# A change to a kernel

A Trainium2 kernel in Tile. Each change is traced through the code before it is run; then its result is given, and at the end why.

## The inputs

From the reference program:

~~~python
D_MODEL = 1024
BATCH = 1
SEQ = 512
DEPTH = 2
HEAD_DIM = 64
N_HEADS = D_MODEL // HEAD_DIM
D_MIX = N_HEADS * HEAD_DIM
GLA_HEADS = N_HEADS // 4
NSA_HEADS = N_HEADS // 2
NSA_KV_HEADS = NSA_HEADS // 4
RET_HEADS = N_HEADS - GLA_HEADS - NSA_HEADS
GLA_W = GLA_HEADS * HEAD_DIM
NSA_W = NSA_HEADS * HEAD_DIM
NSA_KV_W = NSA_KV_HEADS * HEAD_DIM
RET_W = RET_HEADS * HEAD_DIM
GLA_LOWRANK = 16
GLA_TAU = 16.0
CHUNK = 64
CMP_LEN = 32
CMP_STRIDE = 16
CMP_HIDDEN = 128
SLC_LEN = 64
SLC_TOPK = 16
WINDOW = 512
Q_BLOCK = 128
ROPE_THETA = 10000.0
D_FF = 2816
FFN_HALF = 0.5
NORM_EPS = 1e-6
NEG_INF = -1e30
FORCED_SCORE = 1e4
N_ADA = 9
IN_SIZES = (GLA_W, GLA_W, GLA_W, GLA_W, GLA_LOWRANK,
            NSA_W, NSA_KV_W, NSA_KV_W, NSA_KV_W, NSA_KV_W, NSA_KV_W, NSA_KV_W, 3 * NSA_HEADS,
            RET_W, RET_W, RET_W, RET_W)
IN_W = sum(IN_SIZES)
IN_SPLITS = tuple(int(s) for s in np.cumsum(IN_SIZES)[:-1])
kernel_name = 'hybrid_gla_nsa_retnet_macaron_adaln'
def setup_inputs(seed: int = 0) -> dict:
    key = jax.random.key(seed)
    ks = jax.random.split(key, 23)
    f32 = jnp.float32
    def nrm(k, shape, scale):
        return jax.random.normal(k, shape, f32) * scale
    L, D = DEPTH, D_MODEL
    cmp_in = CMP_LEN * HEAD_DIM
    return {
        'x': nrm(ks[0], (BATCH, SEQ, D), 1.0),
        'c': nrm(ks[1], (BATCH, D), 1.0),
        'w_ada': nrm(ks[2], (L, D, N_ADA * D), 0.5 * D ** -0.5),
        'b_ada': nrm(ks[3], (L, N_ADA * D), 0.02),
        'norm_g': 1.0 + nrm(ks[4], (L, 3, D), 0.05),
        'ffn1_in': nrm(ks[5], (L, D, 2 * D_FF), D ** -0.5),
        'ffn1_out': nrm(ks[6], (L, D_FF, D), D_FF ** -0.5),
        'w_in': nrm(ks[7], (L, D, IN_W), D ** -0.5),
        'gla_a2': nrm(ks[8], (L, GLA_LOWRANK, GLA_W), GLA_LOWRANK ** -0.5),
        'gla_a_bias': nrm(ks[9], (L, GLA_W), 0.1),
        'gla_norm_g': 1.0 + nrm(ks[10], (L, HEAD_DIM), 0.05),
        'nsa_pe_k': nrm(ks[11], (L, CMP_LEN, HEAD_DIM), 0.1),
        'nsa_pe_v': nrm(ks[12], (L, CMP_LEN, HEAD_DIM), 0.1),
        'nsa_w1_k': nrm(ks[13], (L, cmp_in, CMP_HIDDEN), cmp_in ** -0.5),
        'nsa_w2_k': nrm(ks[14], (L, CMP_HIDDEN, HEAD_DIM), CMP_HIDDEN ** -0.5),
        'nsa_w1_v': nrm(ks[15], (L, cmp_in, CMP_HIDDEN), cmp_in ** -0.5),
        'nsa_w2_v': nrm(ks[16], (L, CMP_HIDDEN, HEAD_DIM), CMP_HIDDEN ** -0.5),
        'nsa_gate_bias': nrm(ks[17], (L, 3 * NSA_HEADS), 0.1),
        'ret_norm_g': 1.0 + nrm(ks[18], (L, HEAD_DIM), 0.05),
        'w_out': nrm(ks[19], (L, D_MIX, D), D_MIX ** -0.5),
        'ffn2_in': nrm(ks[20], (L, D, 2 * D_FF), D ** -0.5),
        'ffn2_out': nrm(ks[21], (L, D_FF, D), D_FF ** -0.5),
        'final_norm_g': 1.0 + nrm(ks[22], (D,), 0.05),
    }
def setup_inputs(seed=0):
    import zlib
    import numpy as np
    out = dict(_drawn_inputs(seed))
    spreads = {}
    factors = {'gla_a_bias': 8.0,
     'gla_norm_g': 7.096,
     'nsa_pe_k': 8.0,
     'nsa_pe_v': 6.659,
     'nsa_w1_k': 3.261,
     'nsa_w2_k': 3.159,
     'nsa_gate_bias': 8.0,
     'ret_norm_g': 7.678}
    for name, (base, spread) in spreads.items():
        noise = np.random.default_rng([zlib.crc32(name.encode()), seed]).standard_normal(out[name].shape)
        drawn = base * np.exp(spread * noise) if base else spread * noise
        out[name] = jnp.asarray(drawn.astype(out[name].dtype))
    for name, factor in factors.items():
        out[name] = (out[name] * factor).astype(out[name].dtype)
    return out
~~~

## The kernel

This version passes the check below. Parts that the changes do not touch are left out, as marked.

~~~python
import numpy as np
from contextlib import ExitStack
import concourse.bass as bass
import concourse.tile as tile
from concourse import mybir
F32 = mybir.dt.float32
F32R = mybir.dt.float32r
BF16 = mybir.dt.bfloat16
U32 = mybir.dt.uint32
AF = mybir.ActivationFunctionType
ALU = mybir.AluOpType
AX = mybir.AxisListType
PSUM = bass.MemoryType.PSUM
L, D, T, F = 2, 1024, 512, 2816
KC = D // 128
FC = F // 128
FH = FC // 2
NADA = 9
FIRST = 4
EPS = 1e-6
NEG = -1e30
N_CMP = 31
OFF = dict(zip(
# ... lines 24 to 26 left out
def _cols(name, start, n):
    return np.arange(OFF[name] + start, OFF[name] + start + n)
T_UNITS = (
# ... lines 30 to 38 left out
N_UNITS = [("gv", _cols("g_v", 0, 256)), ("gg", _cols("g_g", 0, 256)),
           ("rg", _cols("r_g", 0, 256)), ("rv", _cols("r_v", 0, 256))]
X_COLS = np.concatenate([_cols("n_vs", 0, 128), _cols("n_vw", 0, 128), _cols("n_gate", 0, 24),
                         _cols("g_lr", 0, 16), _cols("n_kc", 0, 128)])
NX = 296
NXK = len(X_COLS)
W_OUT_LIN = np.concatenate([np.arange(0, 256), np.arange(768, 1024)])
W_OUT_NSA = np.concatenate(
# ... lines 47 to 55 left out
    ident = np.eye(128, dtype=f)
# ... lines 57 to 60 left out
    hp = 2 * np.arange(2)[None, :] + (p // 64)[:, None]
# ... lines 62 to 79 left out
def _kfirst(a):
    k, n = a.shape
    return a.reshape(k // 128, 128, n).transpose(1, 0, 2).reshape(128, -1)
# ... lines 83 to 104 left out
    for key, rows in (("wol", W_OUT_LIN), ("won", W_OUT_NSA)):
# ... lines 106 to 113 left out
    w1 = np.stack([nsa_w1_k, nsa_w1_v], 1)
# ... lines 115 to 120 left out
class Weights:
    AHEAD_DMA = 5
    AHEAD_SPLIT = 2
    def __init__(self, nc, pool, bufs_raw, bufs):
        self.nc, self.pool, self.br, self.b = nc, pool, bufs_raw, bufs
        self.units, self.raw, self.hl = [], {}, {}
        self.nd = self.ns = 0
    def add(self, ap, width, split=True):
        self.units.append((ap, width, split))
        return len(self.units) - 1
    def dma_to(self, i):
        while self.nd < len(self.units) and self.nd <= i:
            ap, w, _ = self.units[self.nd]
            t = self.pool.tile([128, D], F32, name="wraw", tag="wraw", bufs=self.br)
            dst = t[:, :w] if len(ap.shape) == 2 else t[:, :w].rearrange("p (i n) -> p i n", n=ap.shape[2])
            self.nc.sync.dma_start(dst, ap)
            self.raw[self.nd] = t
            self.nd += 1
    def split_to(self, i):
        while self.ns < len(self.units) and self.ns <= i:
            j = self.ns
            self.dma_to(j)
            _, w, split = self.units[j]
            r = self.raw.pop(j)
            if split:
                h = self.pool.tile([128, D], F32R, name="whi", tag="whi", bufs=self.b)
                lo = self.pool.tile([128, D], F32R, name="wlo", tag="wlo", bufs=self.b)
                self.nc.scalar.activation(h[:, :w], r[:, :w], AF.Copy)
                (self.nc.gpsimd if j < KC else self.nc.vector).tensor_tensor(lo[:, :w], r[:, :w], h[:, :w].bitcast(F32),
                                                                            op=ALU.subtract)
                self.hl[j] = (h[:, :w], lo[:, :w])
            else:
                self.hl[j] = r[:, :w]
            self.ns += 1
    def advance(self, i):
        n = 1 if i < KC - 1 else self.AHEAD_SPLIT
        self.split_to(i + n)
        self.dma_to(i + (n if n == 1 else self.AHEAD_DMA))
    def use(self, i):
        self.advance(i)
        return self.hl.pop(i)
class Build:
    def __init__(self, tc, a, out, dbg=None, layers=L, stop=None):
        self.tc, self.nc, self.a, self.out, self.dbg = tc, tc.nc, a, out, dbg or (lambda *k: None)
        self.layers, self.stop = layers, stop
        self.bgq = []
        self.nbank = 0
        self.sql = {}
    def bg(self, n=1):
        for _ in range(n):
            if self.bgq:
                self.bgq.pop(0)()
    def pt(self, shape, tag="t", name=None):
        return self.psum.tile(shape, F32, name=name or tag, tag=tag, bufs={"mm": 3, "f": 1, "t": 3, "o": 1}[tag])
    def bank(self, shape=(128, T)):
        self.nbank += 1
        return self.pt(list(shape), "f" if self.nbank % 4 == 0 else "mm", name="mm")
    def load_consts(self):
        nc, cp, a = self.nc, self.const, self.a
        self.ones = cp.tile([128, 128], F32, name="ones")
        nc.vector.memset(self.ones, 1.0)
        self.scratch = cp.tile([128, 1], F32, name="scratch")
        self.eps = cp.tile([128, 1], F32, name="eps")
        nc.vector.memset(self.eps, EPS)
        def ld0(key, shape, dt=F32, eng=None):
            t = cp.tile(shape, dt, name="k_" + key)
            (eng or nc.scalar).dma_start(t, a[key])
            return t
        self.ident = ld0("k_ident", [128, 128])
        self.bada = ld0("bada", [128, L, NADA * KC])
        self.ng = ld0("ng", [128, L, 3, KC])
        def late():
            def ld(key, shape, dt=F32):
                return ld0(key, shape, dt, nc.gpsimd)
            self.fng = ld("fng", [128, KC])
# ... lines 196 to 201 left out
            self.causal = cp.tile([128, 128], BF16, name="causal")
            nc.gpsimd.tensor_copy(self.causal, causal)
            self.identb = cp.tile([128, 128], BF16, name="identb")
            nc.gpsimd.tensor_copy(self.identb, self.ident)
            self.vb = cp.tile([128, 4, 128], F32, name="vb")
            nc.gpsimd.memset(self.vb, 0.0)
            self.hv = cp.tile([128, 2, 2, 32], F32, name="hv")
            nc.gpsimd.memset(self.hv, 0.0)
            self.onat = cp.tile([128, 4, 2, 256], F32, name="onat")
            self.sg = cp.tile([128, 4, 2, 256], F32, name="sg")
            self.stats = cp.tile([128, 2, 2, 4, 2], F32, name="stats")
            self.kcT = cp.tile([128, 2, 32], F32, name="kcT")
            nc.gpsimd.memset(self.kcT, 0.0)
        self.late_consts = late
    def ada_chunk(self, l, f):
        nc = self.nc
        w = self.fp.tile([128, D], F32, name="adaw", tag="adaw", bufs=6)
        nc.sync.dma_start(w, self.a["wada"][l, f])
        def go():
            nc.vector.scalar_tensor_tensor(w, w, 1.0, self.cact, op0=ALU.mult, op1=ALU.mult,
                                           accum_out=self.mod[l][:, f:f + 1])
        return go
    def ada_group(self, l, g):
        pend = []
        def step(f):
            def go():
                pend.append(self.ada_chunk(l, f))
                if len(pend) > 2:
                    pend.pop(0)()
            return go
        def fin():
            while pend:
                pend.pop(0)()
            self.ada_finish(l, g)
        return [step(f) for f in range(8 * g, 8 * g + 8)] + [fin]
    def ada_finish(self, l, g, k=None):
        nc = self.nc
        ks = slice(0, KC) if k is None else slice(k, k + 1)
        m = self.mod[l][:, 8 * g + ks.start:8 * g + ks.stop]
        nc.vector.tensor_tensor(m, m, self.bada[:, l, 8 * g + ks.start:8 * g + ks.stop], op=ALU.add)
        if g % 3 == 1:
            nc.vector.scalar_tensor_tensor(m, m, 1.0, self.ng[:, l, g // 3, ks], op0=ALU.add, op1=ALU.mult)
        if g in (2, 8):
            nc.vector.tensor_scalar(m, m, 0.5, None, op0=ALU.mult)
    def open_sq(self, pool):
        self.sqp = pool
    def square(self, d, half=None):
        nc = self.nc
        if d < KC - 2:
            if d == 0:
                self.sqa = self.sqp.tile([128, T], F32, name="sqa", tag="sqa", bufs=1)
                nc.scalar.activation(self.sqa, self.x[:, d, :], AF.Square)
                return
            sq = self.sqp.tile([128, T], F32, name="sq", tag="sq", bufs=2)
            nc.scalar.activation(sq, self.x[:, d, :], AF.Square)
            nc.gpsimd.tensor_tensor(self.sqa, self.sqa, sq, op=ALU.add)
            return
        if half == 0:
            self.sql[d] = self.sqp.tile([128, T], F32, name=f"sq{d}", tag=f"sq{d}", bufs=1)
        hs = slice(256 * half, 256 * half + 256)
        nc.scalar.activation(self.sql[d][:, hs], self.x[:, d, hs], AF.Square)
    def rstd(self, srcs):
        nc = self.nc
# ... lines 265 to 270 left out
        r = self.sqp.tile([128, n], F32, name="r", tag="r", bufs=2)
# ... lines 272 to 277 left out
        return rb
    def rstd_half(self, half):
        hs = slice(256 * half, 256 * half + 256)
        return self.rstd([t[:, hs] for t in (self.sqa, self.sql[KC - 2], self.sql[KC - 1])])
    def norm(self, l, which, half):
# ... lines 283 to 285 left out
        hs = slice(256 * half, 256 * half + 256)
        for k in range(KC):
            t = self.sqp.tile([128, 256], F32, name="hn", tag="hn", bufs=4)
# ... lines 289 to 295 left out
            else:
                nc.scalar.activation(hh, t, AF.Identity, bias=sh)
                nc.vector.scalar_tensor_tensor(hl, t, sh, hh.bitcast(F32), op0=ALU.add, op1=ALU.subtract)
    def preload_sqrt(self, src):
        self.nc.scalar.activation(self.scratch, src, AF.Sqrt)
    def ada_k(self, k):
        for go in self.ada_go.pop(k):
            go()
        for g in (1, 0):
            self.ada_finish(0, g, k)
    def load_k(self, k):
        if k < KC:
            self.ada_go[k] = [self.ada_chunk(0, 8 * g + k) for g in (1, 0)]
            self.W.dma_to(k)
    def start(self):
# ... lines 311 to 315 left out
        tmp = self.fp.tile([128, FH, T], F32, name="tmp", tag="gl")
# ... lines 317 to 328 left out
        for k in range(KC):
            t = self.sqp.tile([128, T], F32, name="hn0", tag="sg", bufs=2)
# ... lines 331 to 341 left out
    def norms(self, l, which):
        with self.tc.high_priority():
            self.norm(l, which, 0)
            self.norm(l, which, 1)
    def mm3(self, out, w, wk, h, hk, start, stop):
        nc = self.nc
        wh, wl = w
        hh, hl = h
        nc.tensor.matmul(out, wh[:, wk], hh[:, hk], start=start, stop=False)
        nc.tensor.matmul(out, wh[:, wk], hl[:, hk], start=False, stop=False)
        nc.tensor.matmul(out, wl[:, wk], hh[:, hk], start=False, stop=stop)
    def residual(self, d, p, gate, half=None):
        nc = self.nc
        hs = slice(0, T) if half is None else slice(256 * half, 256 * half + 256)
        xd = self.x[:, d, hs]
        nc.vector.scalar_tensor_tensor(xd, p, gate, xd, op0=ALU.mult, op1=ALU.add)
    def plan(self):
        W, a = self.W, self.a
        self.u = {}
        for l in range(self.layers):
            for which in (0, 1, 2):
                if which != 1:
                    w = which // 2
                    if l == 0 and w == 0:
                        for k in range(KC):
                            self.u["first", k] = W.add(
                                a["wfi"][0, 0, 0:FIRST, :, :, 128 * k:128 * k + 128].rearrange("i s p n -> p (i s) n"), D)
                    for half in range(2):
                        for i in range(FH):
                            if l == 0 and w == 0 and half == 0 and i < FIRST:
                                continue
                            for s in range(2):
                                self.u[l, w, "in", half * FH + i, s] = W.add(a["wfi"][l, w, half * FH + i, s], D)
                        for d in range(KC):
                            for q, (k0, k1) in enumerate(((0, 6), (6, 11))):
                                self.u[l, w, "out", half, d, q] = W.add(
                                    a["wfo"][l, w, half, d, :, 128 * k0:128 * k1], 128 * (k1 - k0))
                else:
                    self.plan_mixer(l)
    def plan_mixer(self, l):
        W, a = self.W, self.a
        def n_unit(i):
            for s in range(2):
                self.u[l, "n", N_UNITS[i][0], s] = W.add(a["wn"][l, i, :, 1024 * s:1024 * s + 1024], D)
        def t_unit(*names):
            for n in names:
                i = [x[0] for x in T_UNITS].index(n)
                self.u[l, "t", n] = W.add(a["wt"][l, i], D)
        for i in range(KC // 2):
            self.u[l, "x", i] = W.add(a["wx"][l, :, 2 * NXK * i:2 * NXK * (i + 1)], 2 * NXK)
        t_unit("vc")
        n_unit(0)
        t_unit("gq0", "gk0", "gq1", "gk1")
# ... lines 395 to 399 left out
        for key in ("wol", "won"):
            for q in range(KC // 2):
                self.u[l, key, q] = W.add(a[key][l, q], D)
    def use(self, *key):
        return self.W.use(self.u[key])
    def ffn(self, l, which):
        nc = self.nc
        w = which // 2
        gate = self.mod[l]
        h = (self.hh, self.hl)
        if True:
            gh = self.gh = self.fp.tile([128, FH, T], F32R, name="gh")
            gl = self.gl = self.fp.tile([128, FH, T], F32R, name="gl", tag="gl")
            for half in range(2):
                i = 0
                if l == 0 and which == 0 and half == 0:
                    for j in range(FIRST):
                        self.swiglu(j, self.first_ps[2 * j], self.first_ps[2 * j + 1])
                    i = FIRST
                while i < FH:
                    group = [i, i + 1] if (half == 0 and i == 0) else [i]
                    i += len(group)
                    js = [(j, s) for j in group for s in range(2)]
                    ps = {x: self.bank() for x in js}
                    ws = {}
                    if len(group) == 2:
                        for j, s in js:
                            ws[j, s] = self.use(l, w, "in", half * FH + j, s)
                        order = [(0, k, *x) for k in range(KC) for x in js] + [(1, k, *x) for x in js for k in range(KC)]
                        for hf, k, j, s in order:
                            hs = slice(256 * hf, 256 * hf + 256)
                            self.mm3(ps[j, s][:, hs], ws[j, s], slice(128 * k, 128 * k + 128),
                                     (self.hh[:, k], self.hl[:, k]), hs, k == 0, k == KC - 1)
                        ws.clear()
                    else:
                        for j, s in js:
                            wt = self.use(l, w, "in", half * FH + j, s)
                            for k in range(KC):
                                self.mm3(ps[j, s], wt, slice(128 * k, 128 * k + 128), (self.hh[:, k], self.hl[:, k]),
                                         slice(None), k == 0, k == KC - 1)
                    for j in group:
                        self.swiglu(j, ps[j, 0], ps[j, 1])
                    self.bg(self.bg_rate * len(group))
                def out_mm(d, p, hs, last):
                    for q, (k0, k1) in enumerate(((0, 6), (6, 11))):
                        key = (l, w, "out", half, d, q)
                        if key not in held:
                            held[key] = self.use(*key)
                        wt = held.pop(key) if last else held[key]
                        for k in range(k0, k1):
                            self.mm3(p[:, hs], wt, slice(128 * (k - k0), 128 * (k - k0) + 128), (gh[:, k], gl[:, k]),
                                     hs, k == 0, k == FH - 1)
                held = {}
                tail = 2 if half == 1 else 0
                for d in range(KC - tail):
                    p = self.bank()
                    out_mm(d, p, slice(0, T), True)
                    self.residual(d, p, gate[:, 24 * which + 16 + d:24 * which + 17 + d])
                    if half == 1:
                        self.square(d)
                    self.bg(self.bg_rate)
                if tail:
                    self.halves(range(KC - tail, KC), out_mm, gate, 24 * which + 16)
    def swiglu(self, j, pg, pu):
        nc = self.nc
        sg = self.fp.tile([128, T], F32, name="sg", tag="sg", bufs=2)
        nc.scalar.activation(sg, pg, AF.Silu)
        nc.vector.tensor_tensor(sg, sg, pu, op=ALU.mult)
        nc.scalar.activation(self.gh[:, j, :], sg, AF.Copy)
        nc.vector.tensor_tensor(self.gl[:, j, :], sg, self.gh[:, j, :].bitcast(F32), op=ALU.subtract)
    def halves(self, ds, mm, gate, f):
        ps = {d: self.bank() for d in ds}
        self.preload_sqrt(self.sqa[:, 0:1])
        for hf in range(2):
            hs = slice(256 * hf, 256 * hf + 256)
            for d in ds:
                mm(d, ps[d], hs, hf == 1)
                self.residual(d, ps[d][:, hs], gate[:, f + d:f + d + 1], hf)
                self.square(d, hf)
    def proj_t(self, l, name):
        w = self.use(l, "t", name)
        p = self.bank()
        for k in range(KC):
            self.mm3(p, w, slice(128 * k, 128 * k + 128), (self.hh[:, k], self.hl[:, k]), slice(None),
                     k == 0, k == KC - 1)
        return p
    def proj_n(self, l, name):
        nc = self.nc
        ps = [self.bank((128, 2, 256)) for _ in range(2)]
        for s in range(2):
            wh, wl = self.use(l, "n", name, s)
            for k4 in range(4):
                k = 4 * s + k4
                cs = slice(256 * k4, 256 * k4 + 256)
                for c in range(4):
                    ts = slice(128 * c, 128 * c + 128)
                    o = ps[c // 2][:, c % 2, :]
                    nc.tensor.matmul(o, self.hh[:, k, ts], wh[:, cs], start=(k == 0 and c % 2 == 0), stop=False)
                    nc.tensor.matmul(o, self.hh[:, k, ts], wl[:, cs], start=False, stop=False)
                    nc.tensor.matmul(o, self.hl[:, k, ts], wh[:, cs], start=False,
                                     stop=(k == KC - 1 and c % 2 == 1))
        return ps
    def rotary(self, p, out, raw, scale):
        nc = self.nc
        nc.scalar.activation(raw, p, AF.Copy, scale=scale)
        sw = self.tp.tile([128, T], F32, name="sw", tag="sw", bufs=2)
        for q in range(4):
            nc.sync.dma_start(sw[32 * q:32 * q + 32, :], raw[32 * (q ^ 1):32 * (q ^ 1) + 32, :])
        nc.gpsimd.tensor_tensor(sw, sw, self.sin, op=ALU.mult)
        nc.vector.tensor_tensor(out, raw, self.cos, op=ALU.mult)
        nc.vector.tensor_tensor(out, out, sw, op=ALU.add)
    def mixer(self, l):
        nc, tc = self.nc, self.tc
        self.mp_cm = tc.tile_pool(name="mix", bufs=1, side="right", reuse_waits="tile")
        mp = self.mp = self.mp_cm.__enter__()
        qraw = mp.tile([128, 4, T], F32, name="qraw")
        qrot = mp.tile([128, 4, T], F32, name="qrot")
        krot = mp.tile([128, 2, T], F32, name="krot")
        vnat = mp.tile([128, 4, 256], F32, name="vnat")
        G = mp.tile([128, 4, 24], F32, name="G")
        onat, sg, stats = self.onat, self.sg, self.stats
        with tc.tile_pool(name="mtmp", bufs=1, reuse_waits="tile") as tp:
            self.tp = tp
            gl = tp.tile([128, 4, 40], F32, name="gatelr")
            gb = tp.tile([128, 24], F32, name="gb")
            a2 = tp.tile([16, 256], F32, name="a2")
            w2 = tp.tile([128, 3, 64], F32, name="w2")
            pe = tp.tile([128, 2, 16], F32, name="pe")
            g2 = nc.gpsimd
            def ld(key, shape, dt=F32):
                t = tp.tile(shape, dt, name="k_" + key)
                nc.sync.dma_start(t, self.a["k_" + key])
                return t
            self.glam = ld("glam", [128, 128], U32)
            self.scanm = ld("scanm", [128, T])
            self.aT = [tp.tile([128, 4, 128], F32, name=f"aT{i}") for i in range(2)]
            self.S = tp.tile([128, 8, 128], F32, name="S")
# ... lines 537 to 560 left out
            for c in range(4):
                nc.scalar.activation(vnat[:, c, :], ps[c][:, 0:256], AF.Copy)
                nc.vector.tensor_copy(gl[:, c, :], ps[c][:, 256:296])
            lrp = self.pt([128, T])
            for c in range(4):
                nc.tensor.transpose(lrp[0:16, 128 * c:128 * c + 128], gl[:, c, 24:40], self.ident)
            lrT = tp.tile([16, T], F32, name="lrT")
            nc.scalar.activation(lrT, lrp[0:16, :], AF.Copy)
            self.compress(l, w2, pe, pk)
            for c in range(4):
                nc.vector.tensor_tensor(G[:, c, :], gl[:, c, 0:24], gb, op=ALU.add)
            nc.scalar.activation(G, G, AF.Exp, scale=-1.0)
            nc.vector.tensor_scalar(G, G, 1.0, None, op0=ALU.add)
            nc.vector.reciprocal(G, G)
            self.dbg(f"G{l}", G)
            self.dbg(f"kcT{l}", self.kcT)
            self.dbg(f"vb{l}", self.vb)
            gv = tp.tile([128, 4, 256], F32, name="gv")
            ps = self.proj_n(l, "gv")
            for i in range(2):
                nc.scalar.activation(gv[:, 2 * i:2 * i + 2, :], ps[i], AF.Copy)
            def drain(g):
                for _ in g:
                    pass
            for pr in range(2):
                e = tp.tile([128, T], F32, name="e", tag="e", bufs=1)
                q = tp.tile([128, T], F32, name="rq", tag="rq", bufs=2)
                k = tp.tile([128, T], F32, name="rk", tag="rk", bufs=2)
                p = self.proj_t(l, f"gq{pr}")
                nc.scalar.activation(q, p, AF.Copy, scale=0.125)
                p = self.proj_t(l, f"gk{pr}")
                nc.scalar.activation(k, p, AF.Copy)
                drain(self.gla_pair(l, pr, e, q, k, gv, a2, lrT, onat, stats))
            self.cos, self.sin = ld("cos", [128, T]), ld("sin", [128, T])
            self.dm, self.gq = ld("dm", [128, 4, 128]), ld("gq", [128, 2, 128])
            rv = tp.tile([128, 4, 256], F32, name="rv", tag="w1", bufs=3)
            ps = self.proj_n(l, "rv")
            for i in range(2):
                nc.scalar.activation(rv[:, 2 * i:2 * i + 2, :], ps[i], AF.Copy)
            for pr in range(2):
                q = tp.tile([128, T], F32, name="rq", tag="rq", bufs=2)
                k = tp.tile([128, T], F32, name="rk", tag="rk", bufs=2)
                for t, n, s in ((q, "rq", 1.0), (k, "rk", 0.125)):
                    p = self.proj_t(l, f"{n}{pr}")
                    raw = tp.tile([128, T], F32, name="raw", tag="raw", bufs=2)
                    self.rotary(p, t, raw, s)
                drain(self.ret_pair(l, pr, q, k, rv, onat, stats))
            for i, n in enumerate(("ks", "kw")):
                p = self.proj_t(l, n)
                raw = tp.tile([128, T], F32, name="raw", tag="raw", bufs=2)
# ... lines 611 to 615 left out
        self.op_cm = tc.tile_pool(name="lin", bufs=1, side="right", reuse_waits="tile")
        op = self.op = self.op_cm.__enter__()
        self.oh = op.tile([128, 4, T], F32R, name="oh")
        self.ol = op.tile([128, 4, T], F32R, name="ol")
        self.nsa(l, qraw, qrot, krot, vnat, G)
    def gates(self, l, pool):
        nc, sg = self.nc, self.sg
        ng = pool.tile([128, 2, 64], F32, name="ngb")
        nc.gpsimd.dma_start(ng, self.a["gng"][l:l + 1].to_broadcast([128, 2, 64]))
        for s, n in enumerate(("gg", "rg")):
            ps = self.proj_n(l, n)
            for i in range(2):
                nc.scalar.activation(sg[:, 2 * i:2 * i + 2, s, :], ps[i], AF.Silu)
            v = sg[:, :, s, :].rearrange("p c (h d) -> p c h d", d=64)
            for c in range(4):
                nc.gpsimd.tensor_tensor(v[:, c], v[:, c], ng[:, s:s + 1, :].to_broadcast([128, 4, 64]), op=ALU.mult)
    def compress(self, l, w2, pe, pk):
        nc, tp = self.nc, self.tp
        for kv in range(2):
            p = self.proj_t(l, "vc") if kv else pk
            k2 = tp.tile([128, 2, T], F32, name="k2", tag="gv", bufs=1)
            nc.scalar.activation(k2[0:64, 0, :], p[0:64, :], AF.Copy)
            nc.vector.tensor_copy(k2[0:64, 1, :], p[64:128, :])
            nc.scalar.activation(k2[64:128, 0, 0:T - 1], p[0:64, 1:T], AF.Copy)
            nc.vector.tensor_copy(k2[64:128, 1, 0:T - 1], p[64:128, 1:T])
            kp = tp.tile([128, 16, 2, N_CMP], F32, name="kp", tag="w1", bufs=3)
            for g in range(2):
                src = k2[:, g, :]
                v = bass.AP(tensor=src.tensor, offset=src.offset,
                            ap=[src.ap[0], [2, 16], [16, N_CMP]])
                nc.vector.tensor_tensor(kp[:, :, g, :], v, pe[:, kv, :, None].to_broadcast([128, 16, N_CMP]), op=ALU.add)
            hp = self.pt([128, 2, N_CMP])
            for s in range(2):
                w1 = tp.tile([128, D], F32, name="w1", tag="w1", bufs=3)
                nc.sync.dma_start(w1, self.a["w1"][l, kv, s])
                for m in range(8):
                    nc.tensor.matmul(hp, w1[:, 128 * m:128 * m + 128], kp[:, 8 * s + m].rearrange("p g n -> p (g n)"),
                                     start=(s == 0 and m == 0), stop=(s == 1 and m == 7))
            if kv == 0:
                hk = tp.tile([128, 2 * N_CMP], F32, name="hk")
                nc.scalar.activation(hk, hp.rearrange("p g n -> p (g n)"), AF.Silu)
                kp2 = self.pt([128, 2, N_CMP])
                nc.tensor.matmul(kp2, w2[:, 0:2, :], hk, start=True, stop=True)
                for g in range(2):
                    nc.vector.tensor_copy(self.kcT[64 * g:64 * g + 64, g, 0:N_CMP], kp2[64 * g:64 * g + 64, g, :])
            else:
                for r in range(2):
                    nc.scalar.activation(self.hv[:, r, :, 0:N_CMP], hp, AF.Silu)
                vp = self.pt([128, 64])
                nc.tensor.matmul(vp, self.hv.rearrange("p r g n -> p (r g n)"), w2[:, 2, :], start=True, stop=True)
                for r in range(2):
                    for g in range(2):
                        s = slice(64 * r + 32 * g, 64 * r + 32 * g + 32)
                        for r2 in (r, r + 2):
                            nc.vector.tensor_copy(self.vb[s, r2, 64 * g:64 * g + 64], vp[s, :])
    def gla_pair(self, l, pr, e, q, k, gv, a2, lrT, onat, stats):
        nc, tp = self.nc, self.tp
        def t2(n, bufs=1):
            return tp.tile([128, T], F32, name=n, tag=n, bufs=bufs)
        z = self.pt([128, T])
        nc.tensor.matmul(z, a2[:, 128 * pr:128 * pr + 128], lrT, start=True, stop=True)
        z1 = t2("z1")
        nc.scalar.activation(z1, z, AF.Identity, bias=self.ab[:, l, pr:pr + 1])
# ... lines 679 to 688 left out
        dec = tp.tile([128, 8], F32, name="dec", tag="dec", bufs=1)
# ... lines 690 to 699 left out
        kn = tp.tile([128, 4, 128], F32, name="kn", tag="kn", bufs=1)
        at = [self.pt([128, 4, 128]) for _ in range(2)]
# ... lines 702 to 713 left out
        S = self.S
# ... lines 715 to 740 left out
    def lin_evac(self, o, onat, stats, kind, pr):
        nc, tp = self.nc, self.tp
        dst = onat[:, :, kind, 128 * pr:128 * pr + 128]
        sq = tp.tile([128, 4, 2, 64], F32, name="osq", tag="z1", bufs=1)
# ... lines 745 to 747 left out
        else:
            d4 = dst.rearrange("p c (h d) -> p c h d", d=64)
            o4 = o.rearrange("p c (h d) -> p c h d", d=64)
            mean = tp.tile([128, 4, 2], F32, name="mean", tag="mean", bufs=1)
# ... lines 752 to 755 left out
        nc.vector.tensor_reduce(st, sq, axis=AX.X, op=ALU.add)
    def ret_pair(self, l, pr, q, k, rv, onat, stats):
        nc, tp = self.nc, self.tp
        qd = tp.tile([128, 4, 128], F32, name="ex", tag="ex", bufs=1)
# ... lines 760 to 763 left out
        at = [self.pt([128, 4, 128]) for _ in range(2)]
# ... lines 765 to 769 left out
        for h in range(2):
            am = tp.tile([128, 4, 128], F32, name=f"am{h}", tag=("ki", "ke")[h], bufs=1)
# ... lines 772 to 776 left out
        kn = tp.tile([128, 4, 2, 64], F32, name="kn", tag="kn", bufs=1)
# ... lines 778 to 780 left out
        S = self.S
        kv = self.pt([128, 4, 128])
# ... lines 783 to 823 left out
    def nsa(self, l, qraw, qrot, krot, vnat, G):
        nc, tc = self.nc, self.tc
        np_cm = tc.tile_pool(name="nsa", bufs=1, reuse_waits="tile")
        np_ = np_cm.__enter__()
        nh = self.op.tile([128, 4, T], F32R, name="nh")
        nl = self.op.tile([128, 4, T], F32R, name="nl")
        kh = np_.tile([128, 2, 2, T], F32R, name="kh")
        kl = np_.tile([128, 2, T], F32R, name="kl")
        pcT = np_.tile([128, 4, 2, 128], F32, name="pcT")
        o_t, p_t, q_t = {}, {}, {}
        def stack_k():
            for kind in range(2):
                for g in range(2):
                    gs, og = slice(64 * g, 64 * g + 64), slice(64 - 64 * g, 128 - 64 * g)
                    nc.scalar.activation(kh[gs, kind, g, :], krot[gs, kind, :], AF.Copy)
                    nc.scalar.activation(kh[og, kind, g, :], krot[gs, kind, :], AF.Copy)
                    nc.vector.tensor_tensor(kl[gs, kind, :], krot[gs, kind, :], kh[gs, kind, g, :].bitcast(F32),
                                            op=ALU.subtract)
        def stack_q(qc):
            qs = slice(128 * qc, 128 * qc + 128)
            qk = q_t[qc] = np_.tile([128, 2, 4, 128], F32R, name="qk", tag="qk", bufs=2)
            for g in range(2):
                gs, og = slice(64 * g, 64 * g + 64), slice(64 - 64 * g, 128 - 64 * g)
                nc.scalar.activation(qk[gs, g], qrot[gs, :, qs], AF.Copy)
                nc.vector.tensor_tensor(qk[og, g], qrot[gs, :, qs], qk[gs, g].bitcast(F32), op=ALU.subtract)
        def cmp():
            pc = np_.tile([128, 4, 8, 32], F32, name="pc")
            m8 = np_.tile([128, 4, 8], F32, name="m8")
# ... lines 852 to 879 left out
        def score(qc, kind):
# ... lines 881 to 883 left out
            p = self.hp.tile([128, 8 * T], F32, name="p", tag=("hh", "hl")[kind], bufs=1)
            p = p_t[qc, kind] = p[:, :8 * nk].rearrange("p (h k) -> p h k", h=8)
            nm = np_.tile([128, 8], F32, name="nm", tag="nm", bufs=2)
            sm = np_.tile([128, 8], F32, name="sm", tag="sm", bufs=2)
# ... lines 888 to 913 left out
        def apply(qc, kind):
# ... lines 915 to 920 left out
            for kc in range(qc + 1):
                pts = []
                for g in range(2):
# ... lines 924 to 926 left out
                    pT = np_.tile([128, 4, 128], F32, name="pT", tag="pT", bufs=3)
# ... lines 928 to 943 left out
        def weave(a, b):
            live = [a, b]
            while live:
                for g in list(live):
                    try:
                        next(g)
                    except StopIteration:
                        live.remove(g)
# ... lines 952 to 957 left out
        units = [(qc, kind) for qc in range(4) for kind in range(2)]
# ... lines 959 to 963 left out
        gate = self.mod[l]
        def wo_mm(key, h, hl):
            def mm(d, p, hs, last):
                if d // 2 not in held:
                    held[d // 2] = self.use(l, key, d // 2)
                for k in range(4):
                    self.mm3(p[:, hs], held[d // 2], slice(512 * (d % 2) + 128 * k, 512 * (d % 2) + 128 * k + 128),
                             (h[:, k], hl[:, k]), hs, k == 0, k == 3)
                if last and d % 2:
                    held.pop(d // 2)
            held = {}
            return mm
        mm = wo_mm("wol", self.oh, self.ol)
        for d in range(KC):
            p = self.pt([128, T], "f")
            mm(d, p, slice(0, T), True)
            self.residual(d, p, gate[:, 40 + d:41 + d])
        self.open_h()
        self.qp_cm = tc.tile_pool(name="sq", bufs=1, reuse_waits="tile")
        self.open_sq(self.qp_cm.__enter__())
        mm = wo_mm("won", nh, nl)
        for d in range(KC - 2):
            p = self.bank()
            mm(d, p, slice(0, T), True)
            self.residual(d, p, gate[:, 40 + d:41 + d])
            self.square(d)
        self.halves(range(KC - 2, KC), mm, gate, 40)
    def close_mixer(self):
        self.qp_cm.__exit__(None, None, None)
        self.op_cm.__exit__(None, None, None)
        self.mp_cm.__exit__(None, None, None)
    def open_ffn(self, ada, first=False):
        self.fp_cm = self.tc.tile_pool(name="ffn", bufs=1, side="right", reuse_waits="tile")
        fp = self.fp = self.fp_cm.__enter__()
        self.open_sq(fp)
        if ada:
            self.cact = fp.tile([128, D], F32, name="cact")
            if first:
                row = fp.tile([128, D], F32, name="crow", tag="adaw", bufs=6)[0:1, :]
# ... lines 1003 to 1010 left out
    def open_h(self):
        self.hh = self.hp.tile([128, KC, T], F32R, name="hh", tag="hh", bufs=1)
        self.hl = self.hp.tile([128, KC, T], F32R, name="hl", tag="hl", bufs=1)
    def build(self):
        tc, nc, a = self.tc, self.nc, self.a
        with ExitStack() as es:
            pool = lambda n, **k: es.enter_context(tc.tile_pool(name=n, bufs=1, **k))
# ... lines 1018 to 1022 left out
            self.x = self.const.tile([128, KC, T], F32, name="x")
            self.mod = [self.const.tile([128, NADA * KC], F32, name=f"mod{l}") for l in range(L)]
            self.load_consts()
            self.open_ffn(True, True)
            for q in range(4):
                nc.sync.dma_start(self.x[:, 2 * q:2 * q + 2, :], a["xT"][:, 2 * q:2 * q + 2, :])
            self.hp = pool("h", reuse_waits="tile")
            self.open_h()
            self.start()
# ... lines 1032 to 1056 left out
            with tc.high_priority():
                for hf in range(2):
                    rb = self.rstd_half(hf)
                    hs = slice(256 * hf, 256 * hf + 256)
                    rs = self.sqp.tile([128, 256], F32, name="rs", tag="hn", bufs=4)
# ... lines 1062 to 1071 left out
def kernel(**inputs):
# ... lines 1073 to 1076 left out
    aps = {k: nc.dram_tensor(k, v.shape, mybir.dt.from_np(v.dtype), kind="ExternalInput").ap()
           for k, v in arrays.items()}
    out = nc.dram_tensor("outT", (128, KC, T), F32, kind="ExternalOutput").ap()
# ... lines 1080 to 1085 left out
~~~

## The check

Each version is built for the chip and then run in the instruction-level simulator with its race detector on. The run must end, and the outputs must be finite and agree with the reference within bounds. A version can fail by a data race, a semaphore race, a deadlock, NaN or inf, wrong values, a read of memory that it has not written, or a refusal by the build. The simulator fills memory that was never written with NaN and refuses most reads of bytes that still belong to an earlier tile. Tile gives a tile its slot at its first write; tiles of one tag take their slots in the order in which the code first writes them, while other ready work may be reordered; a deadlock over slots is found when the kernel is built.

## Change 1, to the kernel above

~~~diff
--- before.py
+++ after.py
@@ -17,6 +17,7 @@
 FH = FC // 2
 NADA = 9
 FIRST = 4
+PT = ()
 EPS = 1e-6
 NEG = -1e30
 N_CMP = 31
@@ -125,8 +126,8 @@
         self.nc, self.pool, self.br, self.b = nc, pool, bufs_raw, bufs
         self.units, self.raw, self.hl = [], {}, {}
         self.nd = self.ns = 0
-    def add(self, ap, width, split=True):
-        self.units.append((ap, width, split))
+    def add(self, ap, width, pool=False):
+        self.units.append((ap, width, pool))
         return len(self.units) - 1
     def dma_to(self, i):
         while self.nd < len(self.units) and self.nd <= i:
@@ -140,17 +141,14 @@
         while self.ns < len(self.units) and self.ns <= i:
             j = self.ns
             self.dma_to(j)
-            _, w, split = self.units[j]
+            _, w, pool = self.units[j]
             r = self.raw.pop(j)
-            if split:
-                h = self.pool.tile([128, D], F32R, name="whi", tag="whi", bufs=self.b)
-                lo = self.pool.tile([128, D], F32R, name="wlo", tag="wlo", bufs=self.b)
-                self.nc.scalar.activation(h[:, :w], r[:, :w], AF.Copy)
-                (self.nc.gpsimd if j < KC else self.nc.vector).tensor_tensor(lo[:, :w], r[:, :w], h[:, :w].bitcast(F32),
-                                                                            op=ALU.subtract)
-                self.hl[j] = (h[:, :w], lo[:, :w])
-            else:
-                self.hl[j] = r[:, :w]
+            h = self.pool.tile([128, D], F32R, name="whi", tag="whi", bufs=self.b)
+            lo = self.pool.tile([128, D], F32R, name="wlo", tag="wlo", bufs=self.b)
+            self.nc.scalar.activation(h[:, :w], r[:, :w], AF.Copy)
+            (self.nc.gpsimd if pool else self.nc.vector).tensor_tensor(lo[:, :w], r[:, :w], h[:, :w].bitcast(F32),
+                                                                       op=ALU.subtract)
+            self.hl[j] = (h[:, :w], lo[:, :w])
             self.ns += 1
     def advance(self, i):
         n = 1 if i < KC - 1 else self.AHEAD_SPLIT
@@ -252,9 +250,10 @@
                 self.sqa = self.sqp.tile([128, T], F32, name="sqa", tag="sqa", bufs=1)
                 nc.scalar.activation(self.sqa, self.x[:, d, :], AF.Square)
                 return
+            hs = slice(0, T) if half is None else slice(256 * half, 256 * half + 256)
             sq = self.sqp.tile([128, T], F32, name="sq", tag="sq", bufs=2)
-            nc.scalar.activation(sq, self.x[:, d, :], AF.Square)
-            nc.gpsimd.tensor_tensor(self.sqa, self.sqa, sq, op=ALU.add)
+            nc.scalar.activation(sq[:, hs], self.x[:, d, hs], AF.Square)
+            nc.gpsimd.tensor_tensor(self.sqa[:, hs], self.sqa[:, hs], sq[:, hs], op=ALU.add)
             return
         if half == 0:
             self.sql[d] = self.sqp.tile([128, T], F32, name=f"sq{d}", tag=f"sq{d}", bufs=1)
@@ -365,13 +364,13 @@
                     if l == 0 and w == 0:
                         for k in range(KC):
                             self.u["first", k] = W.add(
-                                a["wfi"][0, 0, 0:FIRST, :, :, 128 * k:128 * k + 128].rearrange("i s p n -> p (i s) n"), D)
+                                a["wfi"][0, 0, 0:FIRST, :, :, 128 * k:128 * k + 128].rearrange("i s p n -> p (i s) n"), D, True)
                     for half in range(2):
                         for i in range(FH):
                             if l == 0 and w == 0 and half == 0 and i < FIRST:
                                 continue
                             for s in range(2):
-                                self.u[l, w, "in", half * FH + i, s] = W.add(a["wfi"][l, w, half * FH + i, s], D)
+                                self.u[l, w, "in", half * FH + i, s] = W.add(a["wfi"][l, w, half * FH + i, s], D, half * FH + i == 1)
                         for d in range(KC):
                             for q, (k0, k1) in enumerate(((0, 6), (6, 11))):
                                 self.u[l, w, "out", half, d, q] = W.add(
@@ -382,13 +381,13 @@
         W, a = self.W, self.a
         def n_unit(i):
             for s in range(2):
-                self.u[l, "n", N_UNITS[i][0], s] = W.add(a["wn"][l, i, :, 1024 * s:1024 * s + 1024], D)
+                self.u[l, "n", N_UNITS[i][0], s] = W.add(a["wn"][l, i, :, 1024 * s:1024 * s + 1024], D, N_UNITS[i][0] in PT)
         def t_unit(*names):
             for n in names:
                 i = [x[0] for x in T_UNITS].index(n)
-                self.u[l, "t", n] = W.add(a["wt"][l, i], D)
+                self.u[l, "t", n] = W.add(a["wt"][l, i], D, n in PT)
         for i in range(KC // 2):
-            self.u[l, "x", i] = W.add(a["wx"][l, :, 2 * NXK * i:2 * NXK * (i + 1)], 2 * NXK)
+            self.u[l, "x", i] = W.add(a["wx"][l, :, 2 * NXK * i:2 * NXK * (i + 1)], 2 * NXK, i == 2)
         t_unit("vc")
         n_unit(0)
         t_unit("gq0", "gk0", "gq1", "gk1")
@@ -399,7 +398,7 @@
         n_unit(2)
         for key in ("wol", "won"):
             for q in range(KC // 2):
-                self.u[l, key, q] = W.add(a[key][l, q], D)
+                self.u[l, key, q] = W.add(a[key][l, q], D, key in PT)
     def use(self, *key):
         return self.W.use(self.u[key])
     def ffn(self, l, which):
@@ -566,7 +565,7 @@
                 nc.tensor.transpose(lrp[0:16, 128 * c:128 * c + 128], gl[:, c, 24:40], self.ident)
             lrT = tp.tile([16, T], F32, name="lrT")
             nc.scalar.activation(lrT, lrp[0:16, :], AF.Copy)
-            self.compress(l, w2, pe, pk)
+            kps = [self.blocks(0, pk, pe), self.blocks(1, self.proj_t(l, "vc"), pe)]
             for c in range(4):
                 nc.vector.tensor_tensor(G[:, c, :], gl[:, c, 0:24], gb, op=ALU.add)
             nc.scalar.activation(G, G, AF.Exp, scale=-1.0)
@@ -579,6 +578,7 @@
             ps = self.proj_n(l, "gv")
             for i in range(2):
                 nc.scalar.activation(gv[:, 2 * i:2 * i + 2, :], ps[i], AF.Copy)
+            self.compress(l, w2, kps)
             def drain(g):
                 for _ in g:
                     pass
@@ -593,7 +593,7 @@
                 drain(self.gla_pair(l, pr, e, q, k, gv, a2, lrT, onat, stats))
             self.cos, self.sin = ld("cos", [128, T]), ld("sin", [128, T])
             self.dm, self.gq = ld("dm", [128, 4, 128]), ld("gq", [128, 2, 128])
-            rv = tp.tile([128, 4, 256], F32, name="rv", tag="w1", bufs=3)
+            rv = tp.tile([128, 4, 256], F32, name="rv", tag="w1", bufs=2)
             ps = self.proj_n(l, "rv")
             for i in range(2):
                 nc.scalar.activation(rv[:, 2 * i:2 * i + 2, :], ps[i], AF.Copy)
@@ -629,45 +629,55 @@
             v = sg[:, :, s, :].rearrange("p c (h d) -> p c h d", d=64)
             for c in range(4):
                 nc.gpsimd.tensor_tensor(v[:, c], v[:, c], ng[:, s:s + 1, :].to_broadcast([128, 4, 64]), op=ALU.mult)
-    def compress(self, l, w2, pe, pk):
+    def blocks(self, kv, p, pe):
         nc, tp = self.nc, self.tp
+        k2 = tp.tile([128, 2, T], F32, name="k2", tag="gv", bufs=1)
+        nc.scalar.activation(k2[0:64, 0, :], p[0:64, :], AF.Copy)
+        nc.vector.tensor_copy(k2[0:64, 1, :], p[64:128, :])
+        nc.scalar.activation(k2[64:128, 0, 0:T - 1], p[0:64, 1:T], AF.Copy)
+        nc.vector.tensor_copy(k2[64:128, 1, 0:T - 1], p[64:128, 1:T])
+        kp = tp.tile([128, 16, 2, N_CMP], F32, name="kp", tag="w1", bufs=2)
+        for g in range(2):
+            src = k2[:, g, :]
+            v = bass.AP(tensor=src.tensor, offset=src.offset,
+                        ap=[src.ap[0], [2, 16], [16, N_CMP]])
+            nc.vector.tensor_tensor(kp[:, :, g, :], v, pe[:, kv, :, None].to_broadcast([128, 16, N_CMP]), op=ALU.add)
+        return kp.rearrange("p m g n -> p m (g n)")
+    def compress(self, l, w2, kps):
+        nc, tp = self.nc, self.tp
+        n = 2 * N_CMP
+        hp = self.pt([128, 128], "o")
+        for s in range(4):
+            w1 = []
+            for kv in range(2):
+                w = tp.tile([128, T], F32, name="w1", tag=("raw", "sw")[kv], bufs=2)
+                nc.sync.dma_start(w, self.a["w1"][l, kv, s // 2, :, T * (s % 2):T * (s % 2) + T])
+                w1.append(w)
+            for m in range(4):
+                for kv in range(2):
+                    nc.tensor.matmul(hp[64 * kv:64 * kv + n, :], kps[kv][:, 4 * s + m], w1[kv][:, 128 * m:128 * m + 128],
+                                     start=(s == 0 and m == 0), stop=(s == 3 and m == 3))
+        hn = tp.tile([128, 128], F32, name="hn")
         for kv in range(2):
-            p = self.proj_t(l, "vc") if kv else pk
-            k2 = tp.tile([128, 2, T], F32, name="k2", tag="gv", bufs=1)
-            nc.scalar.activation(k2[0:64, 0, :], p[0:64, :], AF.Copy)
-            nc.vector.tensor_copy(k2[0:64, 1, :], p[64:128, :])
-            nc.scalar.activation(k2[64:128, 0, 0:T - 1], p[0:64, 1:T], AF.Copy)
-            nc.vector.tensor_copy(k2[64:128, 1, 0:T - 1], p[64:128, 1:T])
-            kp = tp.tile([128, 16, 2, N_CMP], F32, name="kp", tag="w1", bufs=3)
+            nc.scalar.activation(hn[64 * kv:64 * kv + n, :], hp[64 * kv:64 * kv + n, :], AF.Silu)
+        ht = self.pt([128, 2, 64])
+        for kv in range(2):
+            nc.tensor.transpose(ht[:, kv, 0:n], hn[64 * kv:64 * kv + n, :], self.ident[64 * kv:64 * kv + n, 64 * kv:64 * kv + n])
+        hk = tp.tile([128, n], F32, name="hk")
+        nc.scalar.activation(hk, ht[:, 0, 0:n], AF.Copy)
+        for r in range(2):
+            nc.vector.tensor_copy(self.hv[:, r, :, 0:N_CMP], ht[:, 1, 0:n].rearrange("p (g n) -> p g n", g=2))
+        kp2 = self.pt([128, 2, N_CMP])
+        nc.tensor.matmul(kp2, w2[:, 0:2, :], hk, start=True, stop=True)
+        for g in range(2):
+            nc.vector.tensor_copy(self.kcT[64 * g:64 * g + 64, g, 0:N_CMP], kp2[64 * g:64 * g + 64, g, :])
+        vp = self.pt([128, 64])
+        nc.tensor.matmul(vp, self.hv.rearrange("p r g n -> p (r g n)"), w2[:, 2, :], start=True, stop=True)
+        for r in range(2):
             for g in range(2):
-                src = k2[:, g, :]
-                v = bass.AP(tensor=src.tensor, offset=src.offset,
-                            ap=[src.ap[0], [2, 16], [16, N_CMP]])
-                nc.vector.tensor_tensor(kp[:, :, g, :], v, pe[:, kv, :, None].to_broadcast([128, 16, N_CMP]), op=ALU.add)
-            hp = self.pt([128, 2, N_CMP])
-            for s in range(2):
-                w1 = tp.tile([128, D], F32, name="w1", tag="w1", bufs=3)
-                nc.sync.dma_start(w1, self.a["w1"][l, kv, s])
-                for m in range(8):
-                    nc.tensor.matmul(hp, w1[:, 128 * m:128 * m + 128], kp[:, 8 * s + m].rearrange("p g n -> p (g n)"),
-                                     start=(s == 0 and m == 0), stop=(s == 1 and m == 7))
-            if kv == 0:
-                hk = tp.tile([128, 2 * N_CMP], F32, name="hk")
-                nc.scalar.activation(hk, hp.rearrange("p g n -> p (g n)"), AF.Silu)
-                kp2 = self.pt([128, 2, N_CMP])
-                nc.tensor.matmul(kp2, w2[:, 0:2, :], hk, start=True, stop=True)
-                for g in range(2):
-                    nc.vector.tensor_copy(self.kcT[64 * g:64 * g + 64, g, 0:N_CMP], kp2[64 * g:64 * g + 64, g, :])
-            else:
-                for r in range(2):
-                    nc.scalar.activation(self.hv[:, r, :, 0:N_CMP], hp, AF.Silu)
-                vp = self.pt([128, 64])
-                nc.tensor.matmul(vp, self.hv.rearrange("p r g n -> p (r g n)"), w2[:, 2, :], start=True, stop=True)
-                for r in range(2):
-                    for g in range(2):
-                        s = slice(64 * r + 32 * g, 64 * r + 32 * g + 32)
-                        for r2 in (r, r + 2):
-                            nc.vector.tensor_copy(self.vb[s, r2, 64 * g:64 * g + 64], vp[s, :])
+                s = slice(64 * r + 32 * g, 64 * r + 32 * g + 32)
+                for r2 in (r, r + 2):
+                    nc.vector.tensor_copy(self.vb[s, r2, 64 * g:64 * g + 64], vp[s, :])
     def gla_pair(self, l, pr, e, q, k, gv, a2, lrT, onat, stats):
         nc, tp = self.nc, self.tp
         def t2(n, bufs=1):
@@ -982,12 +992,12 @@
         self.qp_cm = tc.tile_pool(name="sq", bufs=1, reuse_waits="tile")
         self.open_sq(self.qp_cm.__enter__())
         mm = wo_mm("won", nh, nl)
-        for d in range(KC - 2):
+        for d in range(KC - 3):
             p = self.bank()
             mm(d, p, slice(0, T), True)
             self.residual(d, p, gate[:, 40 + d:41 + d])
             self.square(d)
-        self.halves(range(KC - 2, KC), mm, gate, 40)
+        self.halves(range(KC - 3, KC), mm, gate, 40)
     def close_mixer(self):
         self.qp_cm.__exit__(None, None, None)
         self.op_cm.__exit__(None, None, None)
~~~

### Trace

1. The hunks, in order.
- `PT = ()`: an empty tuple, so every `in PT` is False.
- `Weights.add` and `split_to`: the third field now picks GpSimd or VectorE for `lo`; every unit is split.
- `square`: for `d < KC - 2`, Square and add work on the slice `hs` of `sq` and `sqa`.
- `plan`, `plan_mixer`: engine flags.
- `mixer`: `blocks` runs twice early; `compress` moves after `gv`; tag `w1` goes from 3 slots to 2.
- `blocks`: `k2` (tag `gv`), `kp` (tag `w1`).
- `compress`: PSUM `hp` (tag `o`, [128,128]), `w` in tags `raw` and `sw`, new `hn`, PSUM `ht` (tag `t`, [128,2,64]) written by two transposes.
- `nsa`: `halves` covers d = 5, 6, 7.

2. Weights. No printed `W.add` call passed `split=False`; lines 395 to 399 are left out. The `lo` operands are all SBUF, legal on GpSimd, and Tile orders `lo` after the ScalarE write of `h`. The flagged units give the same values on GpSimd.

3. `square(5, hf)`. `self.square(0)` writes all of `sqa` in the loop over `range(KC - 3)`. With hf = 0, `sq[:, 0:256]` is written and added into `sqa[:, 0:256]`; with hf = 1, a new `sq` tile does 256:512. Only the written half of each `sq` is read. d = 6, 7 still fill `sql`. `preload_sqrt(self.sqa[:, 0:1])` reads written, non-negative bytes.

4. `halves` with three banks. `ps = {d: self.bank() for d in ds}` takes three consecutive `nbank` values: three `mm` tiles (3 slots) or two `mm` and one `f`. Earlier tiles are released by residuals that depend on none of these. Does the second half's `start=True` spoil the first? It clears bits after the first half's group of that bank is complete, and the data stay. Weights: d = 4 leaves `held[2]`, since `d % 2` is 0; d = 5 pops it at hf = 1; d = 6 fetches `held[3]`, d = 7 pops it. Two units are live, plus `advance` splitting two ahead: four `whi` slots. `self.b` is left out, but `ffn`'s tail holds four units across both halves, a larger demand.

5. Tag `w1` with 2 slots. Writes in order: `kp` for kv = 0, `kp` for kv = 1, `rv`. Both `kp` live until `compress`, which precedes `rv` in the code and needs nothing from it. `k2` has one slot: the second `k2` waits for the two `tensor_tensor` reads of the first, which need only slot 0 of `w1`. Can `gv = tp.tile(..., name="gv")` clash, its default tag being `gv`? Its first write follows both `blocks` calls, and no `k2` is allocated later, so the chain has no cycle. `pk` is read before `proj_t(l, "vc")` as before. The largest `k2` index is 2·15 + 16·30 = 510, inside the written 0:511.

6. Tags `raw` and `sw`. Each gets four [128,512] tiles, s = 0..3, in slots 0, 1, 0, 1; s = 2 waits for the matmuls of s = 0. `bufs=2` and the shape agree with `rotary`, which comes later. SBUF shrinks by one `w1` slot and gains 512 bytes for `hn`.

7. Indices of the first layer. Old: block `8*s + m` met columns `128*m` of half s. New: s = 0, m = 0 gives block 0, half 0, column 0; s = 1, m = 2 gives block 6, half 0, column 512 + 256 = 768 = 128·6; s = 3, m = 3 gives block 15, half 1, column 896 = 128·7. They agree. lhsT is [128,62], rhs [128,128], output [62,128], the transpose of the old `hp`.

8. Two groups open in one bank. kv = 0 writes partitions 0..61 (quadrants 0, 1), kv = 1 writes 64..125 (quadrants 2, 3), both with `start` at s = 0, m = 0. The Trainium skill, PSUM — Partial Sum Buffer, says a first matmul clears bits only in the quadrants it writes and that groups in different quadrants are independent. Both use rows 0..127, so they differ by column tile only, which may share a bank. The single `o` slot is released after the two Silu reads, before `gla_pair`; other users of `o` are left out.

9. `hn`. Rows 0..61 and 64..125 are written by Silu and only those rows are read; 62, 63, 126, 127 of `hp` and `hn` are never touched. `ident[64:126, 64:126]` is an identity block starting at the same partition as its data operand.

10. The transposes into `ht`. `nc.tensor.transpose(ht[:, kv, 0:n], hn[64 * kv:64 * kv + n, :], ...)`:
- kv = 0: operands at SBUF partitions 0..61, output partitions 0..127, bytes 0..247 of the tile.
- kv = 1: operands at partitions 64..125, output partitions 0..127, bytes 256..503.
The tile holds 512 bytes per partition, inside one 2 KiB bank. The Trainium skill, TensorE: Matmul & The Clock Gate, says the row tile follows the start partition of the operands and that matmuls in different row groups run concurrently. So these are row tiles 0 and 64, writing the same bank in all four quadrants.

11. What orders the two writes? They are neighbours on the TensorE queue, touch disjoint bytes, and neither reads the other's result. Tile gives two TensorE instructions on one bank queue order only, which is not enough across row tiles of one tiling mode that write one bank quadrant. The second waits on the second Silu, the first on the first Silu; no wait of the second names the completion of the first. In-order start and end do not prevent overlap. The PSUM page cited in step 8 warns that different row tiles may not access one bank at once, that software must synchronise them, and that such writes raised the collision error at four or more columns; each writes 62. No printed line places a wait between them. This is a PSUM bank conflict.

12. After `ht`. `hk` reads `ht[:, 0, 0:n]` on ScalarE and `hv` reads `ht[:, 1, 0:n]` on VectorE; Tile serialises two engines on one bank. The readers see only written columns. `kp2`, `vp`, `kcT`, `vb` are as before, and `ht`, `kp2`, `vp` fit the three `t` slots. The `dbg` calls now precede `compress` but default to a no-op, and both tiles were memset.

13. Weighing. Slots, indices and first writes close in steps 2 to 9 and 12; no deadlock is expected, and the arithmetic matches the old form. The fault that stands is the pair of transposes from row tiles 0 and 64 into the one bank of `ht`, unordered by any wait on the printed lines. It should surface in layer 0's `compress` as a bank conflict. A refusal at build is the second possibility, and a pass remains if the detector counts queue order as sufficient.

Verdict before the run: it fails with a data race (chance of passing: 30 in 100).

### Result

The version failed with a data race.

~~~text
PsumBankConflict: PSUM bank conflict (core 0): PE WRITE(t_3314) and the earlier PE WRITE(t_3314) both use PSUM bank 1, partitions 0-31, and nothing orders them: the earlier instruction is PE instruction #1993 and engine PE is only synchronized with PE instructions through #1989. PSUM collision: two Tensor Engine matmuls from different row tiles (stationary operands at SBUF partitions 0 and 64, tiling mode 64x128) write the same PSUM bank quadrant (partitions 0-127 and 0-127) without ordering. The PE array runs different row tiles of one tiling mode concurrently; on trn2 this is NRT error 1004 (PSUM_COLLISION) at 4 or more fp32 columns per matmul and silently wrong sums at 1-2 columns.
Prior Instruction I-3315 :  PE Matmult wait:S[Activation_49]>=200 out=[dt.float32@t_3314_set:[[128, 128], [1, 62]]] in=[dt.float32@k_k_ident_72_set:[[128, 62], [1, 62]], dt.float32@hn_3311_set:[[128, 62], [1, 128]]] start_tensor_calc=True stop_tensor_calc=True is_transpose=True tile_size=(64, 128) tile_position=(0, 0)  update:S[PE_49]++1
Current Instruction I-3316 :  PE Matmult wait:S[Activation_49]>=201 out=[dt.float32@t_3314_set+64:[[128, 128], [1, 62]]] in=[dt.float32@k_k_ident_72_set+8256:[[128, 62], [1, 62]], dt.float32@hn_3311_set+8192:[[128, 62], [1, 128]]] start_tensor_calc=True stop_tensor_calc=True is_transpose=True tile_size=(64, 128) tile_position=(64, 0)  update:S[PE_49]++1
~~~

## Trying a fix

Steps 10 and 11 found this fault. In the message, PE #1993 (I-3315, position (0, 0)) and I-3316 (position (64, 0)) write t_3314 at offsets 0 and 64, both in bank 1. PE is synchronized only through #1989. Each row tile needs its own bank.

~~~diff
--- before.py
+++ after.py
@@ -661,11 +661,11 @@
         for kv in range(2):
             nc.scalar.activation(hn[64 * kv:64 * kv + n, :], hp[64 * kv:64 * kv + n, :], AF.Silu)
-        ht = self.pt([128, 2, 64])
+        ht = [self.pt([128, 64]) for _ in range(2)]
         for kv in range(2):
-            nc.tensor.transpose(ht[:, kv, 0:n], hn[64 * kv:64 * kv + n, :], self.ident[64 * kv:64 * kv + n, 64 * kv:64 * kv + n])
+            nc.tensor.transpose(ht[kv][:, 0:n], hn[64 * kv:64 * kv + n, :], self.ident[64 * kv:64 * kv + n, 64 * kv:64 * kv + n])
         hk = tp.tile([128, n], F32, name="hk")
-        nc.scalar.activation(hk, ht[:, 0, 0:n], AF.Copy)
+        nc.scalar.activation(hk, ht[0][:, 0:n], AF.Copy)
         for r in range(2):
-            nc.vector.tensor_copy(self.hv[:, r, :, 0:N_CMP], ht[:, 1, 0:n].rearrange("p (g n) -> p g n", g=2))
+            nc.vector.tensor_copy(self.hv[:, r, :, 0:N_CMP], ht[1][:, 0:n].rearrange("p (g n) -> p g n", g=2))
         kp2 = self.pt([128, 2, N_CMP])
         nc.tensor.matmul(kp2, w2[:, 0:2, :], hk, start=True, stop=True)
~~~

Two live PSUM tiles never share a bank, so the row tiles at 0 and 64 no longer meet. Tag t now takes four tiles in compress: two ht, kp2, vp. With three slots, vp waits for the read of ht[0] into hk, which needs only the first transpose, so no cycle forms. Columns and values stay the same. The remaining risk is a later fault, such as in the three-bank halves, that the first stop hid. Chance of passing: 88 in 100.

The patched version passed the check.

The run confirms that separate tiles for the two transposes remove the conflict and that four tiles pass through the three slots of tag `t`; it was not run on a chip. The patch cures the fault and keeps the two transposes free to overlap, at the price of a second bank. "Each row tile needs its own bank" is too strong: a wait between the two writes would also do.

## Why change 1 failed

The deciding rule comes from the message and from the Trainium skill, PSUM — Partial Sum Buffer: different row tiles of one tiling mode may not write one bank quadrant unless software orders them. Before the change `compress` had no transposes, and its matmuls took operands that start at partition 0.

A chip would be harmed too: when both Silus finish before TensorE reaches the pair, the writes can overlap, and at that width this raises the collision error (not run on a chip).

The trace in hindsight. Steps 10 and 11 decided it, and both hold.

Step 2 rested on the left-out lines 395 to 399, step 4 on the left-out `self.b`, and step 8 on left-out users of tag `o`. The patched version keeps those lines, so the build accepts the slot counts and the simulator accepts the two groups in `hp` (not run on a chip). Step 12 counted three tiles for tag `t`; the patched version has four in `compress`, and the build accepts that too. The result of change 1 settles both doubts of step 13: the build did not refuse the kernel, and the detector did not accept queue order across row tiles.

To carry over. When a change packs two operands at different SBUF start partitions (here 0 and 64) and gives each its own matmul or transpose, check whether the outputs share a PSUM bank and quadrant and, if they do, whether a wait orders the two writes. Queue order on TensorE and disjoint columns do not separate different row tiles of one tiling mode.
